# A change to a kernel

A Trainium2 kernel in raw Bass. Each change is traced through the code before it is run; then its result is given, and at the end why.

## The inputs

From the reference program:

~~~python
D_MODEL = 1024
BATCH = 1
SEQ = 1024
DEPTH = 1
SSM_WIDTH = D_MODEL // 2
SSM_GROUP = 16
SSM_GROUPS = SSM_WIDTH // SSM_GROUP
SSM_STATE = 64
N_HEADS = 8
HEAD_DIM = 64
ATTN_WIDTH = N_HEADS * HEAD_DIM
KV_DIM = HEAD_DIM
IDX_HEADS = 4
IDX_DIM = 64
INDEX_TOPK = 256
Q_BLOCK = 128
N_BRANCH = 2
D_FF = -(-8 * D_MODEL // (3 * 256)) * 256
RMS_EPS = 1e-6
DT_MIN = 1e-3
DT_MAX = 1e-1
IN_SIZES = (SSM_WIDTH, ATTN_WIDTH, KV_DIM, KV_DIM, IDX_HEADS * IDX_DIM, IDX_DIM, IDX_HEADS, N_BRANCH * D_MODEL)
IN_COLS = sum(IN_SIZES)
IN_SPLITS = tuple(int(s) for s in np.cumsum(IN_SIZES)[:-1])
DEPTH_2 = 2
SSD_HEAD_DIM = 64
SSD_WIDTH = D_MODEL
SSD_HEADS = SSD_WIDTH // SSD_HEAD_DIM
SSD_GROUPS = 4
SSD_STATE = 128
SSD_CONV = 4
SSD_CHUNK = 128
SSD_CONV_CH = SSD_WIDTH + 2 * SSD_GROUPS * SSD_STATE
DA_QK_DIM = 64
DA_V_DIM = 128
DA_HEADS = D_MODEL // DA_V_DIM
DA_QK_WIDTH = DA_HEADS * 2 * DA_QK_DIM
DA_WIDTH = DA_HEADS * DA_V_DIM
REL_BUCKETS = 32
REL_MAX_DIST = 128
def setup_inputs(seed=0):
    out = dict(first_inputs(seed))
    for name, value in second_inputs(seed + 1).items():
        if name != "x":
            out[name + "_2"] = value
    return out
def setup_inputs(seed=0):
    import zlib
    import numpy as np
    out = dict(_drawn_inputs(seed))
    spreads = {}
    factors = {'norm1_g': 3.127,
     'A_re': 8.0,
     'B_re': 3.105,
     'B_im': 3.172,
     'C_re': 3.15,
     'C_im': 3.205,
     'b_glu': 8.0,
     'q_norm_g': 8.0,
     'k_norm_g': 8.0,
     'idx_k_norm_g': 6.019}
    for name, (base, spread) in spreads.items():
        noise = np.random.default_rng([zlib.crc32(name.encode()), seed]).standard_normal(out[name].shape)
        drawn = base * np.exp(spread * noise) if base else spread * noise
        out[name] = __import__('jax').numpy.asarray(drawn.astype(out[name].dtype))
    for name, factor in factors.items():
        out[name] = (out[name] * factor).astype(out[name].dtype)
    return out
~~~

## The kernel

This version passes the check below. Parts that the changes do not touch are left out, as marked.

~~~python
from contextlib import ExitStack
import numpy as np
import concourse.bass as bass
from concourse import mybir
from concourse.alu_op_type import AluOpType as ALU
F32 = mybir.dt.float32
F32R = mybir.dt.float32r
U32 = mybir.dt.uint32
ACT = mybir.ActivationFunctionType
AX = mybir.AxisListType
P = 128
L = 1024
D = 1024
TT = L // P
KD = D // P
NC = 512
EPS = 1e-6
DMA = 16
# ... lines 19 to 43 left out
    def sb(self, name, shape, dt=F32, side="left"):
        return self.ctx.enter_context(self.nc.sbuf_tensor(f"{self.tag}_{name}", shape, dt, side=side))
    def ps(self, name, shape, dt=F32):
        return self.ctx.enter_context(self.nc.psum_tensor(f"{self.tag}_{name}", shape, dt))
    def sem(self, name):
        sem = self.ctx.enter_context(self.nc.semaphore(f"{self.tag}_{name}"))
        self.numbers.append(sem.num)
        return sem
# ... lines 52 to 55 left out
        self.eng, self.sem, self.base, self.n = eng, sem, 0, 0
# ... lines 57 to 64 left out
    def turn(self, r, per):
        self.start, self.per = self.base + self.n, per
        self.base, self.n = self.start + r * per, 0
    def end(self, turns):
        assert self.n == self.per, (self.n, self.per)
        self.base, self.n = self.start + turns * self.per, 0
# ... lines 71 to 119 left out
    def load(self, eng, sem):
        at = 0
        for src in self.loads:
            n = src.shape[1]
            eng.dma_start(self.raw[:, :, at:at + n], src.rearrange("(k p) n -> p k n", p=P)).then_inc(sem, DMA)
            at += n
# ... lines 126 to 131 left out
        sq = pl.sb("sq", [P, D])
# ... lines 133 to 135 left out
        pT = pl.ps("pT", [P, KD, NC])
        ld = [pl.sem(f"x_loaded{t}") for t in range(TT)]
# ... lines 138 to 142 left out
        mean = pl.sem("mean_ready")
        root = pl.sem("root_ready")
# ... lines 145 to 235 left out
        self.BC = pl.sb("s_BC", [P, 4, S_J, S_CH])
        self.Bn, self.Cn = self.BC[:, 0:2, :, :], self.BC[:, 2:4, :, :]
        self.cB = late.sb("s_cB", [P, 2, S_J, S_CH], side="right")
        self.wide = late.sb("s_wide", [P, S_CP], side="right")
# ... lines 240 to 249 left out
        self.loaded = pl.sem("s_parameters_loaded")
        self.loads = 2
    def load(self, eng):
        n = 3 * S_J
        eng.dma_start(self.small[:, 0:3, :], self.src[:, 0:n].rearrange("p (a j) -> p a j", a=3)).then_inc(self.loaded, DMA)
        eng.dma_start(self.BC[:, :, :, :], self.src[:, n:].rearrange("p (a j c) -> p a j c", a=4, c=S_CH)).then_inc(self.loaded, DMA)
    def cmul(self, eng, ln, o, a, b, shape, neg=False, at0=0):
# ... lines 257 to 288 left out
        w_ld = pl.sem("w_loaded")
        rounded = pl.sem("w_rounded")
        split = pl.sem("w_split")
        out_st = [pl.sem(f"out_stored{b}") for b in range(B)]
# ... lines 293 to 306 left out
                def load(c):
                    seg, col, width = chunks[c]
                    if c >= 2:
                        sp.wait_ge(split, c - 1)
                    sp.dma_start(raw[:, :, :width], seg[0].rearrange("(k p) n -> p k n", p=P)[:, :, col:col + width]).then_inc(w_ld, DMA)
# ... lines 312 to 477 left out
    NS = 3
# ... lines 479 to 485 left out
        sq = pl.sb("sq", [P, D])
        st = pl.sb("st", [P, 4, TT])
        acc = pl.ps("acc", [P, HT, 2, NC])
        pT = acc[:, :, :, :].rearrange("p t h n -> p (t h) n")
        ld = [pl.sem(f"item_loaded{s}") for s in range(2)]
        res_ld = pl.store_sem("residual_loaded")
        g_ld = pl.sem("gain_loaded")
        rounded = pl.sem("item_rounded")
# ... lines 494 to 499 left out
        mean = pl.sem("mean_ready")
        root = pl.sem("root_ready")
        inv = pl.sem("inverse_ready")
        out_st = pl.store_sem("out_stored")
# ... lines 504 to 670 left out
                def store(t):
                    if final:
                        pool.wait_ge(scaled, t + 1)
                    else:
                        pool.wait_ge(added, t + 1)
                    pool.dma_start(out[t * P:(t + 1) * P, :], y[:, t, :]).then_inc(out_st, DMA)
# ... lines 677 to 711 left out
        w_ld = [pl.sem(f"w_loaded{s}") for s in range(2)]
        rounded = pl.sem("w_rounded")
# ... lines 714 to 717 left out
        out_st = [pl.store_sem(f"out_stored{s}") for s in range(2)]
# ... lines 719 to 766 left out
                def store(i):
                    c, g = i // G, i % G
                    pool.wait_ge(gated, i + 1)
                    pool.dma_start(hT[c * CW + (g // 2) * P:c * CW + (g // 2 + 1) * P, (g % 2) * NC:(g % 2 + 1) * NC],
                                   h[:, i % 2, :]).then_inc(out_st[i % 2], DMA)
# ... lines 772 to 791 left out
        rounded = pl.sem("operand_rounded")
# ... lines 793 to 798 left out
        out_st = [pl.sem(f"out_stored{s}") for s in range(2)]
# ... lines 800 to 869 left out
    R = WI0 + I_H - Q0
# ... lines 871 to 874 left out
        xs = pl.sb("xs", [P, 2, 8, P])
        sq = pl.sb("sq", [P, 2, NH, A_D])
# ... lines 877 to 879 left out
        pT = pl.ps("pT", [P, 2, 8, P])
        acc = pl.ps("acc", [P, B, NC])
        ld = [pl.sem(f"rows_loaded{s}") for s in range(2)]
        g_ld = pl.sem("gains_loaded")
        ones = pl.sem("ones_ready")
        squared = pl.sem("squared")
        mean = pl.sem("mean_ready")
        root = pl.sem("root_ready")
# ... lines 888 to 895 left out
        out_st = [pl.sem(f"scan_stored{b}") for b in range(B)]
# ... lines 897 to 903 left out
                def store(i):
                    n, b = i // 2, i % B
                    sp.wait_ge(moved, i + 1)
                    if i % 2 == 0:
                        sp.dma_start(kept["WT"][:, n * NC:(n + 1) * NC], stage[:, b, :]).then_inc(out_st[b], DMA)
                    else:
                        g = 8 * (n // 2) + n % 2
                        sp.dma_start(kept["K"][:, g:g + 7:2, :], stage[0:S_CH, b, :].rearrange("p (g m) -> p g m", m=P)).then_inc(out_st[b], DMA)
# ... lines 912 to 944 left out
                def move(i):
                    b = i % B
                    act.wait_ge(made, i + 1)
                    if i >= B:
                        act.wait_ge(out_st[b], i // B * DMA)
                    if i % 2 == 0:
                        act.activation(stage[:, b, :], acc[:, b, :], ACT.Copy).then_inc(moved, 1)
                    else:
                        act.activation(stage[0:S_CH, b, :], acc[0:S_CH, b, :], ACT.Copy).then_inc(moved, 1)
# ... lines 954 to 1046 left out
        score = pl.sb("score", [P, sum(width)])
# ... lines 1048 to 1070 left out
        w_ld = [pl.sem(f"w_loaded{s}") for s in range(2)]
        rounded = pl.sem("w_rounded")
# ... lines 1073 to 1075 left out
        out_st = [pl.sem(f"out_stored{b}") for b in range(B)]
# ... lines 1077 to 1084 left out
                def load(c):
                    sp.dma_start(w[:, c % 2, :, :], Wv[:, :, c * CW:(c + 1) * CW]).then_inc(w_ld[c % 2], DMA)
# ... lines 1087 to 1235 left out
def attend_and_scan(nc, tag, F, V, M, ident, yT, p1, prm, kept, ysT):
# ... lines 1237 to 1249 left out
    with Place(nc, tag) as pl:
        raw = pl.sb("raw", [P, 2, L])
        X = pl.sb("X", [P, 2, 2, L], F32R)
# ... lines 1253 to 1258 left out
        yo = pl.sb("yo", [P, L])
# ... lines 1260 to 1279 left out
        skip_w, m8, bias = F[:, 7, 0:S_W], F[:, 7, S_W:S_W + S_J], F[:, 7, S_W + S_J:S_W + S_J + 4]
# ... lines 1281 to 1293 left out
        out_st = [pl.store_sem(f"out_stored{q}") for q in range(2)]
        uc_ld, wt_ld, e_ld, cp_ld, mt_ld, w_ld, skip_ld, bias_ld, m8_ld = (
            pl.sem(n) for n in ("inputs_loaded", "in_weights_loaded", "decays_loaded", "out_weights_loaded", "kernels_loaded",
                                "mix_weights_loaded", "skip_loaded", "mix_bias_loaded", "radius_loaded"))
# ... lines 1298 to 1302 left out
        skipped = pl.sem("skip_ready")
# ... lines 1304 to 1313 left out
        gate = pl.sem("mix_gates_ready")
        gated = pl.sem("mix_gated")
        s_st = pl.sem("scan_output_stored")
        with nc.Block() as block:
# ... lines 1318 to 1390 left out
                def turn(n):
                    qb, a = n % N // 2, n % 2
                    pe.wait_ge(expd, n + 1)
                    if n:
                        pe.wait_ge(moved, n)
                    for c in range(qb + 1):
                        mm = pe.transpose(pE[:, c, :], E[:, a, c * P:(c + 1) * P], ident[:, :])
                    mm.then_inc(turned, 1)
# ... lines 1399 to 1488 left out
                def mask(n):
                    qb, a = n % N // 2, n % 2
                    wide = (qb + 1) * P
                    dve.wait_ge(dots, n + 1)
                    if n >= 3:
                        dve.wait_ge(expd, n - 2)
                    dve.tensor_tensor_reduce(S[:, n % 3, 0:wide], pS[:, a, :, :].rearrange("p a b -> p (a b)")[:, 0:wide],
                                             M[:, mask_at(qb):mask_at(qb) + wide], -A_D ** -0.5, -GONE, ALU.add, ALU.min,
                                             least[:, n % 4, :]).then_inc(masked, 1)
# ... lines 1498 to 1606 left out
            def _(act):
# ... lines 1608 to 1612 left out
                def exps(n):
                    qb, a = n % N // 2, n % 2
                    wide = (qb + 1) * P
# ... lines 1616 to 1619 left out
                def move(n):
                    q, qb, a = n // 2, n % N // 2, n % 2
                    act.wait_ge(turned, n + 1)
                    if q >= 2:
                        act.wait_ge(summed, q - 1)
                    act.activation(ET[:, q % 2, 0:qb + 1, a, :], pE[:, 0:qb + 1, :], ACT.Copy).then_inc(moved, 1)
# ... lines 1626 to 1667 left out
H2, P2, G2, N2 = 16, 64, 4, 128
X2 = H2 * P2
XB2 = X2 + G2 * N2
# ... lines 1671 to 1673 left out
BUCKETS, MAX_DIST = 32, 128
# ... lines 1675 to 1677 left out
def even_inputs(nc, tag, XT, pre, rest, Wx, cw, cb, ident, bcT, xbt, rel_bias, one_hot, skew, far, lam, lam_src):
# ... lines 1679 to 1686 left out
    with Place(nc, tag) as pl:
# ... lines 1688 to 1700 left out
        wide = t[0:BUCKETS + 1, 1, :, :]
# ... lines 1702 to 1704 left out
        pT = pl.ps("pT", [P, 2, TT, P])
        rows = pT[:, 1, :, :].rearrange("p (i k) n -> p i (k n)", i=2)
        w_ld = [pl.sem(f"w_loaded{s}") for s in range(2)]
        rounded = pl.sem("w_rounded")
# ... lines 1709 to 1711 left out
        out_st = [pl.store_sem(f"out_stored{b}") for b in range(B)]
# ... lines 1713 to 1722 left out
        hidden = pl.sem("last_row_set")
# ... lines 1724 to 1739 left out
        with nc.Block() as block:
            @block.sync
            def _(sp):
# ... lines 1743 to 1746 left out
                for k in range(CONV):
                    sp.dma_start(kw[:, k, :], cw[k, :].rearrange("(c p) -> p c", p=P),
                                 allow_slow_non_contiguous=True).then_inc(kernel_ld, DMA)
# ... lines 1750 to 1758 left out
            def _(pe):
                def turn(m):
                    pe.wait_ge(gated, m + 1)
                    if m == 1:
                        pe.wait_ge(row_mv, D_H)
                    if m >= 2:
                        pe.wait_ge(kept, m - 1)
                    for k in range(TT):
                        mm = pe.transpose(pT[:, m % 2, k, :], y[:, m % 2, k * P:(k + 1) * P], ident[:, :])
                    mm.then_inc(turned, 1)
# ... lines 1769 to 1795 left out
            def _(act):
                def gate(m):
                    act.wait_ge(conved, m + 1)
                    act.activation(y[:, m % 2, :], y[:, m % 2, :], ACT.Silu).then_inc(gated, 1)
# ... lines 1800 to 1841 left out
            def _(dve):
# ... lines 1843 to 1852 left out
                def convolve(m):
                    s = m % 2
                    dve.wait_ge(moved, 2 * m + 2)
                    if m >= 2:
                        if m - 2 < TOKEN_TILES:
                            dve.wait_ge(turned, m - 1)
                        if m - 2 >= X2 // P:
                            dve.wait_ge(f_st[s], ((m - 2 - X2 // P) // 2 + 1) * DMA)
# ... lines 1861 to 1868 left out
                dve.memset(tab[BUCKETS:BUCKETS + 1, :], -HUGE).then_inc(hidden, 1)
                dve.memset(x[:, :, 0:CONV - 1], 0.0).then_inc(padded, 1)
                dve.wait_ge(small_ld, 6 * DMA)
                dve.wait_ge(hidden, 1)
                link(dve.tensor_scalar(tab[0:BUCKETS, :], tab[0:BUCKETS, :], D_QK ** 0.5, None, ALU.mult))
                dve.tensor_copy(wide[:, :, :], tab[:, :].unsqueeze(2).to_broadcast([BUCKETS + 1, D_H, P])).then_inc(wided, 1)
                for i in range(2):
                    link(dve.tensor_tensor(lp[:, i, :], lv[:, 2 * i, :], lv[:, 2 * i + 1, :], ALU.mult))
                dve.tensor_reduce(ls[:, 0:2], lp[:, :, :], AX.X, ALU.add).then_inc(dot, 1)
# ... lines 1878 to 1883 left out
                for i in range(N):
# ... lines 1885 to 1888 left out
                    if i in parts:
                        j = place[i]
                        dve.wait_ge(rest_hi, j + 1)
                        if j < B:
                            for s in range(2):
                                dve.wait_ge(f_st[s], (CONV_TILES - X2 // P) // 2 * DMA)
# ... lines 1895 to 1899 left out
            def _(pool):
                def store_features(m):
                    pool.wait_ge(gated, m + 1)
                    pool.dma_start(bcT[(m - X2 // P) * P:(m + 1 - X2 // P) * P, :], y[:, m % 2, :]).then_inc(f_st[m % 2], DMA)
                def store_tokens(m):
                    pool.wait_ge(kept, m + 1)
                    pool.dma_start(xbt[:, m * P:(m + 1) * P].rearrange("(k p) n -> p k n", p=P),
# ... lines 1907 to 1911 left out
                for i in range(N):
# ... lines 1913 to 1930 left out
                    if i % 2 == 0 and 2 <= i <= conv_groups and i // 2 - 1 >= X2 // P:
# ... lines 1932 to 1937 left out
                for s in range(2):
                    pool.wait_ge(f_st[s], (CONV_TILES - X2 // P) // 2 * DMA)
                    pool.wait_ge(t_st[s], TOKEN_TILES // 2 * DMA)
def ssd_mixer(nc, tag, dt, xbt, bcT, z, prm, ident, yT):
    NCH = TT
    KINDS = 6
    DT, EA, DS, EL, NA, A0 = range(KINDS)
    with Place(nc, tag) as pl:
        tri = pl.sb("tri", [P, P])
        neg = pl.sb("neg", [P, P])
        ones = pl.sb("ones", [P, P])
# ... lines 1949 to 1956 stand in the diff
        chain = pl.sem("dve")
        sums = pl.sem("sums")
        a_in = pl.sem("a_ready")
        pre = pl.sem("argument_ready")
        post = pl.sem("exponentials_ready")
        v2 = [v[:, i, :, :].rearrange("p c h -> p (c h)") for i in range(3)]
        p2 = [pr[:, i, :, :].rearrange("p c h -> p (c h)") for i in range(KINDS)]
        with nc.Block() as block:
            @block.sync
            def _(sp):
# ... lines 1967 to 1975 stand in the diff
                pool.memset(neg[:, :], 0.0).then_inc(made, 1)
                pool.memset(ones[:, :], 1.0).then_inc(made, 1)
                pool.wait_ge(made, 3)
                for t, fill in ((tri, 0.0), (neg, -HUGE)):
                    pool.affine_select(out=t[:, :], in_=t[:, :], compare_op=ALU.is_ge, fill=fill, base=0,
                                       pattern=[[1, P]], channel_multiplier=-1).then_inc(made, 1)
                pool.wait_ge(made, 5)
# ... lines 1983 to 1989 stand in the diff
                dve.tensor_scalar(v2[2], v2[0], 0.0, None, ALU.max).then_inc(pre, 1)
                dve.wait_ge(post, 3)
                link(dve.tensor_tensor(p2[DT], v2[0], v2[2], ALU.add))
                link(dve.tensor_scalar(hd[:, 2, :], hd[:, 2, :], -1.0, None, ALU.mult))
                dve.tensor_tensor(pr[:, A0, :, :], pr[:, DT, :, :], hd[:, 2, :].unsqueeze(1).to_broadcast([P, NCH, H2]),
                                  ALU.mult).then_inc(a_in, 1)
                dve.wait_ge(sums, 2)
                dve.wait_ge(post, 5)
                link(dve.tensor_scalar(p2[NA], v2[0], -1.0, None, ALU.mult))
# ... lines 1999 to 2005 stand in the diff
                act.wait_ge(post, 2)
                act.activation(v2[0], v2[1], ACT.Ln, bias=1.0).then_inc(post, 1)
                act.wait_ge(sums, 2)
                act.activation(v2[0], ps0[:, 0, :], ACT.Copy).then_inc(post, 1)
                act.activation(v2[1], ps0[:, 1, :], ACT.Copy).then_inc(post, 1)
                act.activation(p2[EA], ps0[:, 0, :], ACT.Exp)
                act.activation(p2[EL], ps0[:, 1, :], ACT.Exp)
                act.wait_ge(pre, 2)
                act.activation(p2[DS], v2[2], ACT.Exp).then_inc(s_act, 1)
                act.wait_ge(s_act, 1)
            @block.tensor
            def _(pe):
                pe.wait_ge(made, 5)
# ... lines 2019 to 2053 stand in the diff
        yd = pl.sem("diagonal_ready")
        yt = pl.sem("outputs_added")
        ns = pl.sem("new_state_ready")
        stt = pl.sem("state_ready")
        y2 = pl.sem("gated")
        sq = pl.sem("squares_summed")
        mn = pl.sem("mean_ready")
        rt = pl.sem("root_ready")
        iv = pl.sem("inverse_ready")
# ... lines 2063 to 2071 stand in the diff
        def heads(a):
            return a.rearrange("p (h q) -> p h q", q=P2)
# ... lines 2074 to 2235 stand in the diff
    exact = BUCKETS // 2
    large = exact + (np.log(np.maximum(n, 1).astype(np.float32) / exact) / np.log(MAX_DIST / exact)
                     * (BUCKETS - exact)).astype(np.int32)
    bucket = np.where(n < exact, n, np.minimum(large, BUCKETS - 1))
    bucket = np.where(rel < 0, BUCKETS, bucket)
    return (bucket[None, :] == np.arange(BUCKETS + 1)[:, None]).astype(np.float32)
def diff_attend(nc, tag, qkT, vg, skew, far, lam, subln, ident, yT):
    N = 2 * TT
    with Place(nc, tag) as pl:
        near = pl.sb("near", [P, D_H, NEAR])
        X = pl.sb("X", [P, 2, 6, L], F32R)
# ... lines 2247 to 2256 left out
        YT = pl.sb("YT", [P, TT, P])
        sw = pl.sb("sw", [P, 1])
        pS = pl.ps("pS", [P, 2, 2, NC])
        pE = pl.ps("pE", [P, TT, P])
        pO = pl.ps("pO", [P, 2, NC])
# ... lines 2262 to 2264 left out
        w_ld = pl.sem("weight_loaded")
# ... lines 2266 to 2268 left out
        passed_sp = pl.sem("passed_sync")
# ... lines 2270 to 2287 left out
        yt_free = pl.sem("YT_free")
        out_st = pl.store_sem("out_stored")
        def heads(eng, body):
            for h in range(D_H):
                body(h, h % 2, h // 2, h == 0, h == D_H - 1)
        with nc.Block() as block:
            @block.sync
            def _(sp):
                sp.dma_start(sw[:, :], subln.rearrange("(p o) -> p o", o=1), allow_slow_non_contiguous=True).then_inc(w_ld, DMA)
# ... lines 2297 to 2300 left out
                def body(h, s, r):
                    sp.wait_ge(gat, h + 1)
                    sp.sem_inc(passed_sp, 1)
                    for i in range(2):
                        sp.dma_start(VG[:, s, i, :, :], vg[:, bass.ds(i * D + h * P, P)].rearrange("(t p) d -> p t d", p=P)
                                     ).then_inc(vg_ld[s], DMA)
                for h in range(D_H):
                    body(h, h % 2, h // 2)
            @block.gpsimd
            def _(pool):
                pool.sem_inc(yt_free, 1)
                def load(h, s):
                    if h >= 2:
                        pool.wait_ge(logits_done, h - 1)
                    for q in range(2):
                        rows = slice(q * D_QK, (q + 1) * D_QK)
                        pool.dma_start(X[rows, s, 0:2, :], qkT[q][h * P:(h + 1) * P, :].rearrange("(a p) t -> p a t", a=2)).then_inc(x_ld[s], DMA)
                        for i in range(2):
                            pool.dma_start(X[rows, s, 2 + 2 * i:4 + 2 * i, :],
                                           qkT[i][D + h * P:D + (h + 1) * P, :].rearrange("(a p) t -> p a t", a=2)).then_inc(x_ld[s], DMA)
                def store(h):
                    pool.wait_ge(h_mv, 2 * h + 3)
                    pool.dma_start(yT[bass.ds(h * P, P), :], YT[:, :, :].rearrange("p a b -> p (a b)")).then_inc(out_st, DMA)
                    pool.wait_ge(out_st, (h + 1) * DMA)
                    pool.sem_inc(yt_free, 1)
# ... lines 2326 to 2332 left out
            def _(pe):
# ... lines 2334 to 2361 left out
                def turn(h, qb):
# ... lines 2363 to 2378 left out
                def body(h, s, r, first, last):
# ... lines 2380 to 2399 left out
            def _(dve):
# ... lines 2401 to 2405 left out
                def gate(h, s):
                    dve.wait_ge(hn, h + 1)
                    dve.wait_ge(vg_ld[s], (h // 2 + 1) * 2 * DMA)
                    dve.tensor_tensor(O[:, s, :, :], O[:, s, :, :], VG[:, s, 1, :, :], ALU.mult).then_inc(gat, 1)
                def bias(h, s, qb):
# ... lines 2411 to 2432 left out
                def norm(h, s):
# ... lines 2434 to 2448 left out
                def body(h, s, r, first, last):
# ... lines 2450 to 2468 left out
            def _(act):
# ... lines 2470 to 2485 left out
                def exps(h, qb):
                    m, w = h * TT + qb, (qb + 1) * P
                    act.wait_ge(comb, m + 1)
                    for a in range(2):
                        act.wait_ge(masked, 2 * m + a + 3)
                        act.activation(E[:, qb % 2, a, 0:w], S[:, qb % 2, a, 0:w], ACT.Exp, scale=-1.0, bias=mx[:, qb % 4, a, 0:1],
                                       accum_out=mx[:, qb % 4, a, 2:3]).then_inc(expd, 1)
                def move(h, qb):
                    m = h * TT + qb
                    act.wait_ge(turned, m + 3)
                    act.wait_ge(summed, m + 1)
                    act.activation(ET[:, qb % 2, 0:qb + 1, :], pE[:, 0:qb + 1, :], ACT.Copy).then_inc(moved, 1)
                def squares(h, s, qb):
                    m = h * TT + qb
                    act.wait_ge(kept, m + 3)
                    act.wait_ge(sqd, m + 1)
                    act.activation(junk[:, qb % 2, :], O[:, s, qb, :], ACT.Square, accum_out=hs[:, s, 0, qb:qb + 1]).then_inc(sqd, 1)
                def root(h, s):
                    act.wait_ge(hm, h + 1)
                    act.activation(hs[:, s, 2, :], hs[:, s, 1, :], ACT.Sqrt).then_inc(hr, 1)
                def body(h, s, r, first, last):
# ... lines 2507 to 2530 left out
R_H, R_D = 16, 128
R_W = R_H * R_D
LEVELS = 7
HALVES = [P >> (i + 1) for i in range(LEVELS)]
SUBS = LEVELS + 2
HP = P // 2
# ... lines 2537 to 2546 left out
def odd_recurrence(nc, tag, XT, W, lower, masks, norm_w, ident, yT, pre):
    C = TT
# ... lines 2549 to 2577 left out
    with Place(nc, tag) as pl:
# ... lines 2579 to 2582 left out
        ones = pl.sb("ones", [P, P])
        nw = pl.sb("nw", [P, 1])
        Q = pl.sb("Q", [P, 2, L])
        F = pl.sb("F", [P, 3, L])
# ... lines 2587 to 2593 left out
        AT = pl.sb("AT", [P, 2, C, P])
        EL = pl.sb("EL", [P, 2, C])
        ST = pl.sb("ST", [P, R_D])
# ... lines 2597 to 2599 left out
        YT = pl.sb("YT", [P, C, P])
# ... lines 2601 to 2605 left out
        loaded = pl.sem("loaded")
# ... lines 2607 to 2610 left out
        w_ld = pl.sem("w_loaded")
        rounded = pl.sem("w_rounded")
# ... lines 2613 to 2620 left out
        ds = pl.sem("exponents_ready")
        es = pl.sem("exponentials_ready")
        qk = pl.sem("factors_ready")
        pr = pl.sem("product_ready")
# ... lines 2625 to 2628 left out
        tr = pl.sem("transposed")
# ... lines 2630 to 2639 left out
        yt_free = pl.sem("YT_free")
        out_st = pl.sem("out_stored")
# ... lines 2642 to 2657 left out
        with nc.Block() as block:
            @block.sync
            def _(sp):
                def load(o):
                    what, h = head_of(o)
                    if o >= 2:
                        sp.wait_ge(split, o - 1)
                    for i in range(2):
                        col = (2 * what + i) * R_W + h * R_D
                        sp.dma_start(raw[:, :, i * P:(i + 1) * P], Wv[:, :, col:col + P]).then_inc(w_ld, DMA)
# ... lines 2668 to 2705 left out
                def turn(key, of):
                    k = turns[key]
                    if k:
                        pe.wait_ge(tm, k)
                    for c in range(4):
                        mm = pe.transpose(pK[:, c, :], of(4 * key[2] + c), ident[:, :])
                    mm.then_inc(tr, 1)
# ... lines 2713 to 2761 left out
            def _(dve):
# ... lines 2763 to 2793 left out
                def step(n, j):
# ... lines 2795 to 2819 left out
                    if A and j < LEVELS:
                        h = HALVES[j]
                        dve.wait_ge(es, n * LEVELS + j + 1)
                        for e in range(2):
                            for w, x, u in ((1, Q, 1 - e), (0, KK, e)):
                                d = factors(n, j, w)[:, :, :, u, :]
                                last = dve.tensor_tensor(d, sides(x[:, s, :], h)[:, :, e, :, u, :], d, ALU.mult)
# ... lines 2827 to 2875 left out
                def move(key, dst):
                    k = turns[key]
                    act.wait_ge(tr, k + 1)
                    if key[0] == "O":
                        act.activation(dst[:, 0::2, :], pK[:, 0::2, :], ACT.Copy, scale=nw[:, :])
                        act.activation(dst[:, 1::2, ::-1], pK[:, 1::2, :], ACT.Copy, scale=nw[:, :]).then_inc(tm, 1)
                    else:
                        act.activation(dst, pK[:, :, :], ACT.Copy).then_inc(tm, 1)
# ... lines 2884 to 2938 left out
            def _(pool):
# ... lines 2940 to 2951 left out
                def exponents(n, j):
# ... lines 2953 to 2956 left out
                    for e in range(2):
# ... lines 2958 to 2960 left out
                        last = pool.tensor_tensor(factors(n, j, 0)[:, :, :, e, :], mid, b[:, :, :, e, :], ALU.subtract)
# ... lines 2962 to 3003 left out
    xbt, bcT = scratch("x_b", L, 2 * X2), scratch("b_c", 2 * G2 * N2, L)
    qkT = tuple(nc.dram_tensor(n, (2 * D, L), F32R, kind="Internal").ap() for n in ("q_k_hi", "q_k_lo"))
    vg, skew = scratch("v_g", L, 2 * D), scratch("skew", P * D_H * SKEW)
    yT, x3 = scratch("y_even", 2 * D, L), scratch("x3", L, D)
    yhT = scratch("y_odd", R_W, L)
    with ExitStack() as ctx:
        ident = ctx.enter_context(nc.sbuf_tensor("ident", [P, P], F32))
# ... lines 3011 to 3088 left out
~~~

## The check

Each version is built for the chip and then run in the instruction-level simulator with its race detector on. The run must end, and the outputs must be finite and agree with the reference within bounds. A version can fail by a data race, a semaphore race, a deadlock, NaN or inf, wrong values, a read of memory that it has not written, or a refusal by the build. The simulator fills memory that was never written with NaN and refuses most reads of bytes that still belong to an earlier tile.

## Change 1, to the kernel above

~~~diff
--- before.py
+++ after.py
@@ -1949,8 +1949,7 @@
         pr = pl.sb("pr", [P, KINDS, NCH, H2])
         v = pl.sb("v", [P, 3, NCH, H2])
         hd = pl.sb("hd", [P, 4, H2])
-        nw = pl.sb("nw", [P, KD])
-        ps0 = pl.ps("ps0", [P, 2, NCH * H2])
+        ps0 = pl.ps("ps0", [P, 4, NCH * H2])
         loaded = pl.sem("loaded")
         made = pl.sem("masks_made")
         s_act = pl.sem("act")
@@ -1967,9 +1966,7 @@
                 sp.dma_start(pr[:, DT, :, :], dt.rearrange("(c p) h -> p c h", p=P)).then_inc(loaded, DMA)
                 for i, n in ((0, "dt_bias"), (1, "A_log"), (3, "D")):
                     sp.dma_start(hd[:, i, :], prm[n].partition_broadcast(P)).then_inc(loaded, DMA)
-                sp.dma_start(nw[:, :], prm["norm_w"].rearrange("(k p) -> p k", p=P),
-                             allow_slow_non_contiguous=True).then_inc(loaded, DMA)
-                sp.wait_ge(loaded, 5 * DMA)
+                sp.wait_ge(loaded, 4 * DMA)
             @block.gpsimd
             def _(pool):
                 pool.memset(tri[:, :], 1.0).then_inc(made, 1)
@@ -1983,7 +1980,7 @@
             @block.vector
             def _(dve):
                 link = Link(dve, chain)
-                dve.wait_ge(loaded, 5 * DMA)
+                dve.wait_ge(loaded, 4 * DMA)
                 link(dve.tensor_tensor(v[:, 0, :, :], pr[:, DT, :, :], hd[:, 0, :].unsqueeze(1).to_broadcast([P, NCH, H2]),
                                        ALU.add))
                 link(dve.scalar_tensor_tensor(v2[1], v2[0], -1.0, v2[0], ALU.mult, ALU.max))
@@ -1999,7 +1996,7 @@
                 dve.tensor_tensor(v2[2], v2[1], v2[0], ALU.subtract).then_inc(pre, 1)
             @block.scalar
             def _(act):
-                act.wait_ge(loaded, 5 * DMA)
+                act.wait_ge(loaded, 4 * DMA)
                 act.activation(hd[:, 2, :], hd[:, 1, :], ACT.Exp).then_inc(post, 1)
                 act.wait_ge(pre, 1)
                 act.activation(v2[1], v2[1], ACT.Exp, scale=-1.0).then_inc(post, 1)
@@ -2019,35 +2016,37 @@
                 pe.wait_ge(a_in, 1)
                 pe.matmul(ps0[:, 0, :], tri[:, :], p2[A0], start=True, stop=True, skip_group_check=True).then_inc(sums, 1)
                 pe.matmul(ps0[:, 1, :], ones[:, :], p2[A0], start=True, stop=True, skip_group_check=True).then_inc(sums, 1)
-        X = pl.sb("X", [P, 2, X2 + G2 * N2])
-        BC = pl.sb("BC", [P, 2, 2 * G2, P])
-        Z = pl.sb("Z", [P, 2, X2])
-        cp = pl.sb("cp", [P, 2, KINDS, H2])
-        TA = pl.sb("TA", [P, H2, P])
-        R = pl.sb("R", [P, 2, 4, P])
+        NS = 3
+        X = pl.sb("X", [P, NS, XB2])
+        BC = pl.sb("BC", [P, NS, 2 * G2, P])
+        Z = pl.sb("Z", [P, NS, X2])
         LT = pl.sb("LT", [P, 2, 4, P])
         SC = pl.sb("SC", [P, H2, P])
         Xd = pl.sb("Xd", [P, X2])
         Xs = pl.sb("Xs", [P, X2])
         XD = pl.sb("XD", [P, X2])
-        Y = pl.sb("Y", [P, X2])
+        Y = pl.sb("Y", [P, 2, X2])
         SQ = pl.sb("SQ", [P, X2])
         ST = pl.sb("ST", [P, X2])
-        YT = pl.sb("YT", [P, KD, P])
-        sm = pl.sb("sm", [P, 4])
+        YT = pl.sb("YT", [P, 2, KD, P])
+        sm = pl.sb("sm", [P, 2, 4])
+        wide = pl.sb("wide", [P, X2])
+        hidden = pl.sb("hidden", [P, P], F32R)
+        unit = pl.sb("unit", [P, P], F32R)
         pCB = pl.ps("pCB", [P, G2, P])
         pR = pl.ps("pR", [P, 2, 4, P])
         pYd = pl.ps("pYd", [P, H2, P2])
         pYo = pl.ps("pYo", [P, X2])
-        ld = [pl.sem(f"chunk_loaded{s}") for s in range(2)]
-        cop = pl.sem("values_copied")
-        ta = pl.sem("triangle_ready")
+        pT = ps0
+        ld = [pl.sem(f"chunk_loaded{s}") for s in range(NS)]
+        w_ld = pl.sem("norm_weight_loaded")
+        rounded = pl.sem("mask_rounded")
         xd = pl.sem("dt_x_ready")
         xs = pl.sem("decayed_x_ready")
+        xk = pl.sem("skip_ready")
         y1 = pl.sem("skip_added")
         cbS = pl.sem("CB_ready")
         rS = pl.sem("sums_ready")
-        msk = pl.sem("sums_masked")
         lt = pl.sem("decay_ready")
         sc = pl.sem("scores_ready")
         yo = pl.sem("off_diagonal_ready")
@@ -2063,9 +2062,7 @@
         yn = pl.sem("normed")
         tr = pl.sem("transposed")
         ev = pl.sem("features_moved")
-        out_st = pl.sem("out_stored")
-        passed_sp = pl.sem("passed_sync")
-        yt_free = pl.sem("YT_free")
+        out_st = [pl.sem(f"out_stored{s}") for s in range(2)]
         chain2 = pl.sem("dve2")
         def bc64(a):
             return a.unsqueeze(2).to_broadcast([P, H2, P2])
@@ -2074,162 +2071,214 @@
         with nc.Block() as block:
             @block.sync
             def _(sp):
-                sp.sem_inc(yt_free, 1)
-                def load(c, s):
-                    sp.dma_start(X[:, s, :], xbt[bass.ds(c * P, P), 0:XB2]).then_inc(ld[s], DMA)
-                    sp.dma_start(BC[:, s, :, :], bcT[:, bass.ds(c * P, P)].rearrange("(g n) l -> n g l", n=P)
-                                 ).then_inc(ld[s], DMA)
-                    sp.dma_start(Z[:, s, :], z[bass.ds(c * P, P), :]).then_inc(ld[s], DMA)
+                def load(c):
+                    s = c % NS
+                    if c >= NS:
+                        sp.wait_ge(y2, c - NS + 1)
+                        sp.wait_ge(ns, c - NS + 1)
+                    sp.dma_start(X[:, s, :], xbt[c * P:(c + 1) * P, 0:XB2]).then_inc(ld[s], DMA)
+                    sp.dma_start(BC[:, s, :, :], bcT[:, c * P:(c + 1) * P].rearrange("(g n) l -> n g l", n=P)).then_inc(ld[s], DMA)
+                    sp.dma_start(Z[:, s, :], z[c * P:(c + 1) * P, :]).then_inc(ld[s], DMA)
                 def store(c):
-                    sp.wait_ge(ev, 2 * c + 3)
-                    sp.sem_inc(passed_sp, 1)
-                    sp.dma_start(yT[:, bass.ds(c * P, P)].rearrange("(k p) l -> p k l", p=P), YT[:, :, :]
-                                 ).then_inc(out_st, DMA)
-                    sp.wait_ge(out_st, (c + 1) * DMA)
-                    sp.sem_inc(yt_free, 1)
-                load(0, 0)
-                load(1, 1)
-                def body(c, s, r):
-                    sp.wait_ge(tr, 2 * c + 6)
-                    sp.sem_inc(passed_sp, 1)
-                    load(c + 2, s)
+                    sp.wait_ge(ev, 2 * c + 2)
+                    sp.dma_start(yT[:, c * P:(c + 1) * P].rearrange("(k p) l -> p k l", p=P), YT[:, c % 2, :, :]).then_inc(out_st[c % 2], DMA)
+                load(0)
+                sp.dma_start(wide[:, :], prm["norm_w"].partition_broadcast(P)).then_inc(w_ld, DMA)
+                load(1)
+                load(2)
+                for c in range(NCH):
+                    if c + NS < NCH:
+                        load(c + NS)
                     store(c)
-                pairs(sp, NCH - 2, body)
-                store(NCH - 2)
-                store(NCH - 1)
+                for s in range(2):
+                    sp.wait_ge(out_st[s], NCH // 2 * DMA)
             @block.gpsimd
             def _(pool):
-                def body(c, s, r):
-                    pool.wait_ge(tr, 2 * c + 2)
-                    pool.tensor_copy(cp[:, s, :, :].unsqueeze(2), pr[:, :, bass.ds(c, 1), :]).then_inc(cop, 1)
-                    pool.wait_ge(cop, c + 1)
-                    if s == 1:
-                        pool.wait_ge(rS, 4 * c)
-                    else:
-                        pool.wait_ge(yt, c + 1)
-                    pool.tensor_tensor(TA[:, :, :], tri[:, :].unsqueeze(1).to_broadcast([P, H2, P]),
-                                       cp[:, s, A0, :].unsqueeze(2).to_broadcast([P, H2, P]), ALU.mult).then_inc(ta, 1)
-                    pool.wait_ge(ld[s], (r + 1) * 3 * DMA)
-                    pool.wait_ge(yd, c + 1)
-                    pool.tensor_tensor(heads(Xd[:, :]), heads(X[:, s, 0:X2]), bc64(cp[:, s, DT, :]), ALU.mult).then_inc(xd, 1)
+                def by_dt(c):
+                    pool.wait_ge(ld[c % NS], (c // NS + 1) * 3 * DMA)
+                    if c:
+                        pool.wait_ge(yd, c)
+                    pool.tensor_tensor(heads(Xd[:, :]), heads(X[:, c % NS, 0:X2]), bc64(pr[:, DT, c, :]), ALU.mult).then_inc(xd, 1)
                     pool.wait_ge(xd, c + 1)
-                    pool.wait_ge(ns, c + 1)
-                    pool.tensor_tensor(heads(Xs[:, :]), heads(Xd[:, :]), bc64(cp[:, s, DS, :]), ALU.mult).then_inc(xs, 1)
-                    pool.tensor_tensor(heads(XD[:, :]), heads(X[:, s, 0:X2]), bc64(hd[:, 3, :]), ALU.mult).then_inc(xs, 1)
-                    pool.wait_ge(xs, 2 * c + 2)
-                    pool.wait_ge(yt, c + 2)
-                    pool.tensor_tensor(Y[:, :], Y[:, :], XD[:, :], ALU.add).then_inc(y1, 1)
-                pairs(pool, NCH, body)
+                pool.tensor_copy(hidden[:, :], neg[:, :]).then_inc(rounded, 1)
+                pool.wait_ge(rounded, 1)
+                pool.tensor_copy(unit[:, :], ident[:, :]).then_inc(rounded, 1)
+                pool.wait_ge(rounded, 2)
+                by_dt(0)
+                for c in range(NCH):
+                    if c + 1 < NCH:
+                        if c:
+                            pool.wait_ge(ns, c)
+                        pool.tensor_tensor(heads(Xs[:, :]), heads(Xd[:, :]), bc64(pr[:, DS, c, :]), ALU.mult).then_inc(xs, 1)
+                        pool.wait_ge(xs, c + 1)
+                    pool.tensor_tensor(heads(XD[:, :]), heads(X[:, c % NS, 0:X2]), bc64(hd[:, 3, :]), ALU.mult).then_inc(xk, 1)
+                    pool.wait_ge(xk, c + 1)
+                    if c + 1 < NCH:
+                        by_dt(c + 1)
+                    pool.wait_ge(yt, c + 1)
+                    pool.tensor_tensor(Y[:, c % 2, :], Y[:, c % 2, :], XD[:, :], ALU.add).then_inc(y1, 1)
+                    pool.wait_ge(y1, c + 1)
             @block.tensor
             def _(pe):
-                pe.sem_inc(yd, 1)
-                pe.sem_inc(ns, 1)
-                pe.sem_inc(tr, 4)
-                def body(c, s, r):
-                    pe.wait_ge(ld[s], (r + 1) * 3 * DMA)
-                    pe.wait_ge(yt, c + 1)
+                def keys(c):
+                    s = c % NS
+                    pe.wait_ge(ld[s], (c // NS + 1) * 3 * DMA)
+                    if c:
+                        pe.wait_ge(sc, G2 * c)
                     for g in range(G2):
                         mm = pe.matmul(pCB[:, g, :], BC[:, s, g, :], BC[:, s, G2 + g, :], start=True, stop=True,
                                        skip_group_check=True)
                     mm.then_inc(cbS, 1)
-                    pe.wait_ge(ta, c + 1)
-                    pe.wait_ge(ev, 2 * c + 1)
-                    for i in range(G2):
-                        pe.wait_ge(msk, 4 * c + i + 1)
-                        pe.matmul(pR[:, i % 2, :, :], ones[:, :], TA[:, 4 * i:4 * i + 4, :], start=True,
-                                  stop=True).then_inc(rS, 1)
+                def sums(c, i):
+                    k = G2 * c + i
+                    if k >= 2:
+                        pe.wait_ge(lt, k - 1)
+                    pe.matmul(pR[:, i % 2, :, :], unit[:, :], hidden[:, :].unsqueeze(1).to_broadcast([P, 4, P]), start=True,
+                              stop=False, skip_group_check=True)
+                    for h in range(4):
+                        mm = pe.matmul(pR[:, i % 2, h, :], pr[:, A0, c, 4 * i + h:4 * i + h + 1].to_broadcast([P, P]), tri[:, :],
+                                       start=False, stop=h == 3, skip_group_check=True)
+                    mm.then_inc(rS, 1)
+                def off_diagonal(c):
                     pe.wait_ge(stt, c + 1)
                     for g in range(G2):
-                        mm = pe.matmul(pYo[:, g * 256:(g + 1) * 256], BC[:, s, G2 + g, :], ST[:, g * 256:(g + 1) * 256],
+                        mm = pe.matmul(pYo[:, g * 256:(g + 1) * 256], BC[:, c % NS, G2 + g, :], ST[:, g * 256:(g + 1) * 256],
                                        start=True, stop=True, skip_group_check=True)
                     mm.then_inc(yo, 1)
+                def diagonal(c):
                     pe.wait_ge(xd, c + 1)
+                    if c:
+                        pe.wait_ge(yt, c)
                     for h in range(H2):
                         if h % 4 == 0:
-                            pe.wait_ge(sc, 4 * c + h // 4 + 3)
+                            pe.wait_ge(sc, G2 * c + h // 4 + 1)
                         mm = pe.matmul(pYd[:, h, :], SC[:, h, :], Xd[:, h * P2:(h + 1) * P2], start=True, stop=True,
                                        skip_group_check=True)
                     mm.then_inc(yd, 1)
-                    pe.wait_ge(xs, 2 * c + 2)
-                    pe.wait_ge(yt, c + 2)
+                def new_state(c):
+                    pe.wait_ge(xs, c + 1)
+                    pe.wait_ge(yt, c + 1)
                     for g in range(G2):
-                        mm = pe.matmul(pYo[:, g * 256:(g + 1) * 256], X[:, s, X2 + g * P:X2 + (g + 1) * P],
+                        mm = pe.matmul(pYo[:, g * 256:(g + 1) * 256], X[:, c % NS, X2 + g * P:X2 + (g + 1) * P],
                                        Xs[:, g * 256:(g + 1) * 256], start=True, stop=True, skip_group_check=True)
                     mm.then_inc(ns, 1)
+                def turn(c):
                     pe.wait_ge(yn, c + 1)
                     for h in range(2):
+                        if 2 * c + h:
+                            pe.wait_ge(ev, 2 * c + h)
                         for k in range(4):
-                            kk = 4 * h + k
-                            mm = pe.transpose(pR[:, h, k, :], Y[:, kk * P:(kk + 1) * P], ident[:, :])
+                            mm = pe.transpose(pT[:, k, :], Y[:, c % 2, (4 * h + k) * P:(4 * h + k + 1) * P], ident[:, :])
                         mm.then_inc(tr, 1)
-                pairs(pe, NCH, body)
+                pe.wait_ge(rounded, 2)
+                keys(0)
+                sums(0, 0)
+                sums(0, 1)
+                for c in range(NCH):
+                    sums(c, 2)
+                    sums(c, 3)
+                    off_diagonal(c)
+                    if c:
+                        turn(c - 1)
+                    diagonal(c)
+                    if c + 1 < NCH:
+                        keys(c + 1)
+                        sums(c + 1, 0)
+                        sums(c + 1, 1)
+                        new_state(c)
+                turn(NCH - 1)
             @block.scalar
             def _(act):
-                act.sem_inc(lt, 2)
-                def body(c, s, r):
-                    for i in range(G2):
-                        act.wait_ge(msk, 4 * c + i + 3)
-                        act.wait_ge(sc, 4 * c + i + 1)
-                        for h in range(4):
-                            e = act.activation(LT[:, i % 2, h, :], R[:, i % 2, h, :], ACT.Exp,
-                                               bias=cp[:, s, NA, 4 * i + h:4 * i + h + 1])
-                        e.then_inc(lt, 1)
+                def decays(c, i):
+                    k = G2 * c + i
+                    act.wait_ge(rS, k + 1)
+                    if k >= 2:
+                        act.wait_ge(sc, k - 1)
+                    for h in range(4):
+                        e = act.activation(LT[:, i % 2, h, :], pR[:, i % 2, h, :], ACT.Exp, bias=pr[:, NA, c, 4 * i + h:4 * i + h + 1])
+                    e.then_inc(lt, 1)
+                def squares(c):
                     act.wait_ge(y2, c + 1)
-                    act.activation(SQ[:, :], Y[:, :], ACT.Square, accum_out=sm[:, 0:1]).then_inc(sq, 1)
+                    if c:
+                        act.wait_ge(sq, c)
+                    act.activation(SQ[:, :], Y[:, c % 2, :], ACT.Square, accum_out=sm[:, c % 2, 0:1]).then_inc(sq, 1)
+                def root(c):
                     act.wait_ge(mn, c + 1)
-                    act.activation(sm[:, 2:3], sm[:, 1:2], ACT.Sqrt).then_inc(rt, 1)
-                pairs(act, NCH, body)
+                    act.activation(sm[:, c % 2, 2:3], sm[:, c % 2, 1:2], ACT.Sqrt).then_inc(rt, 1)
+                def move(c):
+                    if c >= 2:
+                        act.wait_ge(out_st[c % 2], c // 2 * DMA)
+                    for h in range(2):
+                        act.wait_ge(tr, 2 * c + h + 1)
+                        act.activation(YT[:, c % 2, 4 * h:4 * h + 4, :], pT[:, :, :], ACT.Copy).then_inc(ev, 1)
+                for c in range(NCH):
+                    decays(c, 0)
+                    if c:
+                        squares(c - 1)
+                    decays(c, 1)
+                    decays(c, 2)
+                    if c:
+                        root(c - 1)
+                    decays(c, 3)
+                    if c:
+                        move(c - 1)
+                squares(NCH - 1)
+                root(NCH - 1)
+                move(NCH - 1)
             @block.vector
             def _(dve):
-                dve.sem_inc(msk, 2)
-                dve.sem_inc(sc, 2)
-                dve.sem_inc(ev, 1)
-                dve.sem_inc(yt, 1)
                 link = Link(dve, chain2)
-                link(dve.memset(ST[:, :], 0.0))
-                dve.sem_inc(stt, 1)
-                def body(c, s, r):
-                    if s == 0:
-                        link.turn(r, 4)
-                    def mask(i):
-                        dve.wait_ge(rS, 4 * c + i + 1)
-                        dve.wait_ge(lt, 4 * c + i + 1)
-                        dve.tensor_tensor(R[:, i % 2, :, :], pR[:, i % 2, :, :],
-                                          neg[:, :].unsqueeze(1).to_broadcast([P, 4, P]), ALU.add).then_inc(msk, 1)
-                    mask(0)
+                def score(c, i):
+                    k = G2 * c + i
+                    dve.wait_ge(lt, k + 1)
                     dve.wait_ge(cbS, c + 1)
+                    if c:
+                        dve.wait_ge(yd, c)
+                    dve.tensor_tensor(SC[:, 4 * i:4 * i + 4, :], LT[:, i % 2, :, :], pCB[:, i, :].unsqueeze(1).to_broadcast([P, 4, P]),
+                                      ALU.mult).then_inc(sc, 1)
+                def add_state(c):
+                    dve.wait_ge(ns, c + 1)
+                    dve.tensor_tensor(ST[:, :], ST[:, :], pYo[:, :], ALU.add).then_inc(stt, 1)
+                def gate(c):
+                    dve.wait_ge(y1, c + 1)
+                    dve.tensor_tensor(Y[:, c % 2, :], Y[:, c % 2, :], Z[:, c % NS, :], ALU.mult).then_inc(y2, 1)
+                def mean(c):
+                    dve.wait_ge(sq, c + 1)
+                    dve.tensor_scalar(sm[:, c % 2, 1:2], sm[:, c % 2, 0:1], 1.0 / X2, EPS, ALU.mult, ALU.add).then_inc(mn, 1)
+                def norm(c):
+                    dve.wait_ge(rt, c + 1)
+                    dve.reciprocal(sm[:, c % 2, 3:4], sm[:, c % 2, 2:3]).then_inc(iv, 1)
+                    dve.wait_ge(iv, c + 1)
+                    if c == 0:
+                        dve.wait_ge(w_ld, DMA)
+                    dve.scalar_tensor_tensor(Y[:, c % 2, :], Y[:, c % 2, :], sm[:, c % 2, 3:4], wide[:, :], ALU.mult, ALU.mult).then_inc(yn, 1)
+                dve.memset(ST[:, :], 0.0).then_inc(stt, 1)
+                for c in range(NCH):
+                    score(c, 0)
+                    if c:
+                        add_state(c - 1)
+                        gate(c - 1)
+                    score(c, 1)
+                    if c:
+                        mean(c - 1)
+                    score(c, 2)
+                    if c:
+                        norm(c - 1)
+                    score(c, 3)
+                    dve.wait_ge(yo, c + 1)
+                    if c >= 2:
+                        dve.wait_ge(tr, 2 * (c - 1))
+                    y = Y[:, c % 2, :]
+                    link(dve.tensor_tensor(heads(y), heads(pYo[:, :]), bc64(pr[:, EA, c, :]), ALU.mult))
                     dve.wait_ge(yd, c + 1)
-                    for i in range(G2):
-                        if i + 1 < G2:
-                            mask(i + 1)
-                        dve.wait_ge(lt, 4 * c + i + 3)
-                        dve.tensor_tensor(SC[:, 4 * i:4 * i + 4, :], LT[:, i % 2, :, :],
-                                          pCB[:, i, :].unsqueeze(1).to_broadcast([P, 4, P]), ALU.mult).then_inc(sc, 1)
-                    dve.wait_ge(yo, c + 1)
-                    dve.wait_ge(tr, 2 * c + 4)
-                    link(dve.tensor_tensor(heads(Y[:, :]), heads(pYo[:, :]), bc64(cp[:, s, EA, :]), ALU.mult))
-                    dve.wait_ge(yd, c + 2)
-                    dve.tensor_tensor(heads(Y[:, :]), heads(Y[:, :]), pYd[:, :, :], ALU.add).then_inc(yt, 1)
-                    link(dve.tensor_tensor(heads(ST[:, :]), heads(ST[:, :]), bc64(cp[:, s, EL, :]), ALU.mult))
-                    dve.wait_ge(y1, c + 1)
-                    dve.tensor_tensor(Y[:, :], Y[:, :], Z[:, s, :], ALU.mult).then_inc(y2, 1)
-                    dve.wait_ge(ns, c + 2)
-                    dve.tensor_tensor(ST[:, :], ST[:, :], pYo[:, :], ALU.add).then_inc(stt, 1)
-                    dve.wait_ge(sq, c + 1)
-                    dve.tensor_scalar(sm[:, 1:2], sm[:, 0:1], 1.0 / X2, EPS, ALU.mult, ALU.add).then_inc(mn, 1)
-                    dve.wait_ge(rt, c + 1)
-                    dve.reciprocal(sm[:, 3:4], sm[:, 2:3]).then_inc(iv, 1)
-                    dve.wait_ge(iv, c + 1)
-                    dve.tensor_scalar(Y[:, :], Y[:, :], sm[:, 3:4], None, ALU.mult).then_inc(yn, 1)
-                    dve.wait_ge(yt_free, c + 1)
-                    for h in range(2):
-                        dve.wait_ge(tr, 2 * c + h + 5)
-                        dve.tensor_tensor(YT[:, 4 * h:4 * h + 4, :], pR[:, h, :, :],
-                                          nw[:, 4 * h:4 * h + 4].unsqueeze(2).to_broadcast([P, 4, P]),
-                                          ALU.mult).then_inc(ev, 1)
-                    if s == 1:
-                        link.end(NCH // 2)
-                pairs(dve, NCH, body)
+                    dve.tensor_tensor(heads(y), heads(y), pYd[:, :, :], ALU.add).then_inc(yt, 1)
+                    if c + 1 < NCH:
+                        if c == 0:
+                            dve.wait_ge(stt, 1)
+                        link(dve.tensor_tensor(heads(ST[:, :]), heads(ST[:, :]), bc64(pr[:, EL, c, :]), ALU.mult))
+                gate(NCH - 1)
+                mean(NCH - 1)
+                norm(NCH - 1)
 def bucket_one_hot():
     rel = 2 * P - 1 - np.arange(SKEW)
     n = np.maximum(rel, 0)
~~~

### Trace

1. Hunks in order.
 - Setup: drops `nw`, and `ps0` goes from `[P, 2, 128]` to `[P, 4, 128]`.
 - `loaded` waits go from 5 to 4 DMAs.
 - Tiles: three slots for `X`, `BC`, `Z`; two for `Y`, `YT`, `sm`. New `wide`, `hidden`, `unit`; `cp`, `TA`, `R` removed; `pT = ps0`.
 - Semaphores: three `ld`, new `w_ld`, `rounded`, `xk`, two `out_st`; `cop`, `ta`, `msk`, `passed_sp`, `yt_free` removed.
 - All five engine programs are rewritten as static loops over `NCH` = 8, without the pre-increments.

2. PSUM space. `ps0` is 4·128·4 = 2048 bytes, one bank. `pCB` takes 1, `pR` 2, `pYd` 2, `pYo` 2. The total is 8 banks, exactly the 8 the Trainium skill's PSUM page gives, so nothing overflows. SBUF adds 18432 (`X`) + 12288 + 12288 + 4096 + 8192 + 12288 + 8192 + 4096 + 4096 + 8192 + 4096 + 1024, about 97 KB, with a few KB from the setup tiles. That is far below 208 KiB.

3. `loaded`. Remaining DMAs are `dt` plus three `hd` rows, four in all, and 4·16 is waited by sync, vector and scalar. `hd[:, 3]` (D) is among them.

4. Reads of `pr` without `cp`. PE reads A0, scalar reads NA, vector reads EA and EL, pool reads DT and DS. All are produced in the first block: A0 before `a_in`, NA before `pre` reaches 2, EA and EL before `s_act`, which scalar waits on. The old pool copied these in the second block, and vector read `neg` there, with no wait of their own, so the block boundary orders them. Its implementation is not printed.

5. The new mask-and-sum matmuls. Is the accumulation right? The first, `unit` by `hidden` broadcast to `[P, 4, P]`, has N = 512, starts the bank and sets all written-bits. The four `start=False` matmuls each cover 128 of those columns, so they add. Result at [m, l] is neg[m, l] + Σ_p A0[p, h]·tri[p, l], the old `ones`-times-`TA` sum plus the mask. Stationary operand `pr[..., k:k+1].to_broadcast([P, P])` is a step-0 free pattern with partitions in dim 0. Both operands of the first are F32R, both of the rest F32. The mixed dtypes share only the fp32 destination. `hidden` holds 0 or -HUGE, one nonzero product per element; HUGE's value is not printed, but unmasked entries get exact 0. Scalar then adds NA and takes Exp, as before.

6. Who writes `hidden` and `unit`? Pool copies both, incrementing `rounded`; PE opens with `pe.wait_ge(rounded, 2)`. Both are SBUF to SBUF, legal for pool.

7. `pR` and `LT` rings. `sums` with k waits `lt` ≥ k-1, meaning decays k-2 has finished reading the slot. `decays` waits `rS` ≥ k+1 and `sc` ≥ k-1, so score k-2 has read `LT`. For k = 2: lt ≥ 1, sc ≥ 1. For k = 31: 30 and 30. Both ask for exactly the count that the slot's last reader gives.

8. `pCB` and `SC`. `keys(c+1)` waits `sc` ≥ 4(c+1), all scores of c. `score(c, i)` waits `yd` ≥ c before rewriting `SC`, and `diagonal` waits `sc` ≥ 4c+i+1. Closed.

9. `pYo` is shared by the off-diagonal and new-state products. off_diagonal(c) waits `stt` ≥ c+1: the memset gives 1, add_state(c-1) gives c+1, and it is the last reader. new_state(c) waits `yt` ≥ c+1, after vector's read into `Y`. Vector's add_state waits `ns` ≥ c+1. `ST` scaling follows `yo` ≥ c+1, so PE has finished reading, and that wait also implies the earlier `ST` write landed. `pYd` is rewritten after `yt` ≥ c.

10. Pool buffers. by_dt(c+1) waits `yd` ≥ c+1 and follows the pool's own `xs` wait, so both readers of `Xd` are done. `Xs` waits `ns` ≥ c. `XD` for c comes after `y1` ≥ c. In the last trip `Xs`, new_state and the state scaling are all skipped under the same condition `c + 1 < NCH`.

11. Input slots. load(3) waits `y2` ≥ 1 and `ns` ≥ 1. `y2` follows `y1`, which follows `xk` and `xd`; `ns` covers `keys`, off_diagonal and the `X` read in new_state. Z's only reader is the gate. load(7) waits 5 and 5, and `ns` reaches 7. Does the gate read Z without its own `ld` wait? Pool waited all three DMAs, (c//3+1)·48, before `y1`. DMAs of one slot never mix between rounds, because the waiters of the earlier round are behind `y2` and `ns`.

12. `Y`, `sm`, `SQ`. Writing `Y[c%2]` waits `tr` ≥ 2(c-1), both transposes of c-2. The first product passes through `link`, then the sum increments `yt`; pool adds, then gate, squares, norm, each on its predecessor's count. Link's body is not printed; it was used on the same pair before. `sm` columns: `sq`, `mn`, `rt`, `iv` each reach c+1 before the next reader. `SQ` rewrite waits `sq` ≥ c.

13. Transposes. `pT[:, k, :]` is 128 columns; turn waits `ev` ≥ 2c+h and move waits `tr` ≥ 2c+h+1. Nothing accumulates, so bits do not matter. `wide` is the broadcast of 1024 norm weights indexed by feature, equal to the old `nw` after transposition; `w_ld` is waited before its first read. `YT[c%2]` rewrite waits `out_st[c%2]` ≥ (c//2)·16; store(6) follows 48, and the final wait is 64 each.

14. Deadlock, middle trip c = 3. Scalar runs decays(3,0), squares(2) needing gate(2). Vector runs score(3,0), add_state(2) needing `ns` 3. PE issued new_state(2) after sums(3,0) and sums(3,1), which need `lt` 11 and 12 from decays of c = 2. gate(2) needs pool's add, past by_dt(3), which needs `yd` 3: given. Then decays(3,1), score(3,1), mean(2); decays(3,2) needs sums(3,2), after new_state(2). root(2), norm(2), decays(3,3), score(3,3). PE's turn(2) needs `yn` 3 and an `ev` from move(2), which scalar reaches after decays(3,3). That needs sums(3,3), issued before the turn. No cycle. In trip 0 every guard `if c` drops the backward wait. The tail: `yt` 8, `y1` 8, `y2`, `sq`, `mn`, `rt`, `yn`, turn(7), move(7), store(7), all forward.

15. Names and operands. `def sums` is local to the PE program, so the first block's semaphore is untouched; `mean` and `root` are local likewise. No vector instruction takes two PSUM inputs: `LT` with `pCB`, `Y` with `pYd`, `ST` with `pYo`. PSUM writes are all fp32.

16. Weighing. No open fault remains. The riskiest new access is PE's accumulate onto the mask in `pR`; it is closed by the full-bank `start=True` matmul and `pe.wait_ge(lt, k - 1)`. The remaining doubt lies in how the builder treats a broadcast stationary operand and an F32R-then-F32 group. A pass is forecast.

Verdict before the run: it passes the check (chance of passing: 84 in 100).

### Result

The version passed the check. It also gave the right result on a Trainium2 chip.

## Why change 1 passed

A near version produced NaN or inf:

~~~text
NonfiniteError: dt.float32@ssd_pR_set:[[1024, 128], [1, 128]]_acted has 1596 nonfinite elements, 9.7412109375%
~~~

From that version to this one:

~~~diff
--- before.py
+++ after.py
@@ -2134,9 +2134,10 @@
                     if k >= 2:
                         pe.wait_ge(lt, k - 1)
+                    pe.matmul(pR[:, i % 2, :, :], unit[:, :], hidden[:, :].unsqueeze(1).to_broadcast([P, 4, P]), start=True,
+                              stop=False, skip_group_check=True)
                     for h in range(4):
-                        pe.matmul(pR[:, i % 2, h, :], pr[:, A0, c, 4 * i + h:4 * i + h + 1].to_broadcast([P, P]), tri[:, :],
-                                  start=True, stop=False, skip_group_check=True)
-                    pe.matmul(pR[:, i % 2, :, :], unit[:, :], hidden[:, :].unsqueeze(1).to_broadcast([P, 4, P]), start=False,
-                              stop=True, skip_group_check=True).then_inc(rS, 1)
+                        mm = pe.matmul(pR[:, i % 2, h, :], pr[:, A0, c, 4 * i + h:4 * i + h + 1].to_broadcast([P, P]), tri[:, :],
+                                       start=False, stop=h == 3, skip_group_check=True)
+                    mm.then_inc(rS, 1)
                 def off_diagonal(c):
                     pe.wait_ge(stt, c + 1)
~~~

The riskiest place is the accumulation group in `pR`. It puts five matmuls into one 2 KiB bank: one 512-column mask product, then four 128-column sums. The Trainium skill's PSUM page decides the case: a `start=True` matmul clears the written-bits of the whole bank in the quadrants it writes, and a later non-start matmul adds where a bit is set and overwrites where it is clear. Here the only `start=True` is the full-bank `unit`/`hidden` product. It sets all 512 columns, so each `start=False` head sum adds to the mask.

The near version gave each of the four head sums `start=True`. Each one cleared the bits of the heads before it, so only head 3's 128 columns kept theirs. The mask product, `start=False`, then overwrote heads 0 to 2 with bare 0 or -HUGE. Scalar next computes Exp with `bias=pr[:, NA, ...]`, where NA is the negated running sum of the negative A0, hence positive. With the sum lost, nothing offsets that bias, and Exp likely overflows to inf at unmasked entries. The message names `ssd_pR_set` after an activation, with 1596 nonfinite elements. That is 9.7412% of 128 × 128 = 16384, one head's tile. The head and the operand values are not shown.

The trace in hindsight. Step 5 decided it: the full-bank first matmul "sets all written-bits", and the four head sums add to it. Step 7 closes reuse of the two `pR` and `LT` slots, and step 14 closes the order of the engines. Step 12 rested on `Link`, whose body is left out, and step 4 on the block boundary. Step 16 left open a broadcast stationary operand and a group that goes from F32R to F32; the simulator pass and the right result on the chip settle both for this kernel.

To carry over. When a `start=False` matmul is to add to what earlier matmuls wrote in a PSUM bank, check that no further `start=True` one in that bank and the same quadrants comes between; a `start=True` on part of the bank makes the next non-start matmul on the other parts overwrite them.
